# A change to a kernel

A Trainium2 kernel in raw Bass. Each change is traced through the code before it is run; then its result is given, and at the end why.

## The inputs

From the reference program:

~~~python
D_MODEL = 1024
BATCH = 1
SEQ = 1024
DEPTH = 2
DEC_BATCH = 8
DEC_SEQ = 1
PAST_LEN = 4096
PAGE_SIZE = 128
MIX_W = D_MODEL
MLA_V = 128
MLA_W = D_MODEL // 2
MLA_HEADS = MLA_W // MLA_V
MLA_NOPE = 128
MLA_ROPE = 64
MLA_QK = MLA_NOPE + MLA_ROPE
Q_LORA = (3 * D_MODEL) // 8
KV_LORA = D_MODEL // 4
ROPE_THETA = 10000.0
ATTN_SCALE = MLA_QK ** -0.5
Q_BLOCK = 128
RWKV_W = D_MODEL // 4
RWKV_HEAD = 64
RWKV_HEADS = RWKV_W // RWKV_HEAD
DECAY_LORA = 64
ICLR_LORA = 64
SHIFT_W = 3 * RWKV_W + DECAY_LORA + ICLR_LORA
GN_EPS = 64e-5
GM_W = D_MODEL // 4
GM_GROUPS = 4
GM_GROUP_W = GM_W // GM_GROUPS
CHUNK = 128
IN_SPLITS = (Q_LORA, KV_LORA, MLA_ROPE, MLA_W, SHIFT_W, RWKV_W, GM_W, GM_W, GM_W)
IN_W = Q_LORA + KV_LORA + MLA_ROPE + MLA_W + SHIFT_W + RWKV_W + 3 * GM_W
RMS_EPS = 1e-6
kernel_name = "hybrid_mla_rwkv7_gmlp_step"
F32 = jnp.float32
~~~

The reference program's inputs, by name, type and shape:

~~~text
x_prompt: float32 [1, 1024, 1024]
x_sample: float32 [8, 1, 1024]
c_prompt: float32 [1, 1024]
c_sample: float32 [8, 1024]
cache_ckv: float32 [2, 320, 128, 256]
cache_kpe: float32 [2, 320, 128, 64]
page_table: int32 [8, 32]
state_wkv: float32 [2, 8, 4, 64, 64]
state_shift: float32 [2, 8, 896]
w_ada: float32 [2, 1024, 3072]
b_ada: float32 [2, 3072]
norm_pre_g: float32 [2, 1024]
norm_post_g: float32 [2, 1024]
w_in: float32 [2, 1024, 3136]
q_norm_g: float32 [2, 384]
kv_norm_g: float32 [2, 256]
w_uq: float32 [2, 384, 4, 192]
w_uk: float32 [2, 256, 4, 128]
w_uv: float32 [2, 256, 4, 128]
rw_mu: float32 [2, 896]
rw_w0: float32 [2, 256]
rw_w_decay_up: float32 [2, 64, 256]
rw_a0: float32 [2, 256]
rw_w_a_up: float32 [2, 64, 256]
rw_k_k: float32 [2, 256]
rw_k_a: float32 [2, 256]
rw_r_k: float32 [2, 4, 64]
rw_lnx_g: float32 [2, 256]
rw_lnx_b: float32 [2, 256]
gm_ln_g: float32 [2, 256]
gm_ln_b: float32 [2, 256]
gm_w_s: float32 [2, 4, 128, 128]
gm_b_s: float32 [2, 4, 128]
w_out: float32 [2, 1024, 1024]
~~~

## The kernel

This version passes the check below. Parts that the changes do not touch are left out, as marked.

~~~python
import itertools
from contextlib import ExitStack
import numpy as np
import concourse.bass as bass
from concourse import mybir
F32 = mybir.dt.float32
I32 = mybir.dt.int32
ALU = mybir.AluOpType
ACT = mybir.ActivationFunctionType
AX = mybir.AxisListType
P = 128
D = 1024
KT = D // P
S = 1024
NS = 8
T = S + NS
# ... lines 17 to 20 left out
NV_ = 68
# ... lines 22 to 28 left out
HT, QT = T // 2, T // 4
V_BADA, V_PRE, V_POST, V_QN, V_MU, V_W0, V_A0, V_KK, V_KA, V_RK, V_LG, V_LB, V_W00, V_B0 = (
# ... lines 31 to 38 left out
NCONST = C_ROPE + 9 * 96
BLOCKS = ([(f"q{i}", i * 128, 128) for i in range(3)]
# ... lines 41 to 47 left out
KVC0, KVW = 384, 320
# ... lines 49 to 81 left out
def bass_hybrid_trunk(nc, a):
    with ExitStack() as ctx:
# ... lines 84 to 86 left out
        def sem(name):
            if name not in made:
                made[name] = ctx.enter_context(nc.semaphore(name))
            return made[name]
# ... lines 91 to 94 left out
        PB = ctx.enter_context(nc.psum_tensor("PB", [P, 8, 512], F32))
        R0 = sb("R0", [P, 8 * T])
        R1 = sb("R1", [P, 4096])
        RB = sb("RB", [P, 25792])
        R2, R3 = RB[:, 0:10 * T], RB[:, 10 * T:10 * T + 15416]
        R4 = sb("R4", [P, 7 * (T + 1)])
        WUQ = sb("WUQ", [P, 2304])
        CST = sb("CST", [P, NCONST])
        cT = sb("cT", [P, KT, 9])
        vec = sb("vec", [P, NV_])
        modT = sb("modT", [P, 24, 9])
        sc1 = sb("sc1", [P, KT, 9])
# ... lines 107 to 121 left out
        ident = CST[:, C_ID:C_ID + P]
# ... lines 123 to 126 left out
        hT = R2[:, 0:8 * T].rearrange("p (k t) -> p k t", t=T)
        xt = RB[:, 8 * T:8 * T + 9 * D].rearrange("p (t d) -> p t d", d=D)
        ring = R1[:, 0:4096].rearrange("p (s k c) -> p s k c", s=4, c=P)
        pT = R4[:].rearrange("p (j t) -> p j t", t=T + 1)
        ada = [R4[:, 0:2048], R4[:, 2048:4096], R4[:, 4096:6144], RB[:, 19520:21568], RB[:, 21568:23616],
               RB[:, 23616:25664]]
        gwt = [R0[:, 1024 * k:1024 * (k + 1)] for k in range(4)] + [R4[:, 1024 * k:1024 * (k + 1)] for k in range(3)] + [R4[:, 5976:7000]]
        grw = R4[:, 6232:6488]
        cP = lnb[:].rearrange("p (k m) -> p k m", m=32)
# ... lines 136 to 139 left out
        wkv_in = R4[:, 3096:3096 + 2560].rearrange("p (k c) -> p k c", c=KVW)
# ... lines 141 to 150 left out
        kvraw = R3[:, 10312:10312 + 9 * KVW].rearrange("p (t c) -> p t c", c=KVW)
# ... lines 152 to 157 left out
        ss = small[:, 0:9]
        ms = small[:, 9:18]
        rx = small[:, 18:27]
        mhalf = small[:, 27:60]
        ORD = [0, 1, 2, 3, 4, 5, 8, 6, 7]
        rows = lambda t: P if t < NT else NS
        LAST = ORD[8]
        EDGE = ["s_vec", "s_mw0", "s_mw1", "s_mw2", "s_mw3", "s_x", "s_xh", "shift_full", "mw_used", "am_done", "mt_full", "mod_ready",
                "ss_done", "ms_ready", "rx_ready", "xn_ready", "tr_full", "tr_act", "tr_dve", "cp_ready", "s_y0", "s_y1", "s_y2",
                "om_full", "om_done", "mn_full", "mn_done", "cs_done", "vr_full", "ve_done", "sd_done", "gn_done", "o_full", "os_done",
                "om_ready", "or_ready", "ot_done", "y_done", "s_wo0", "s_wo1", "s_wo2", "s_wo3", "s_wo4", "s_gate", "s_or", "s_uv", "clear_done"]
        s_c = sem("s_c")
        edge = [sem(n) for n in EDGE]
        s_vec, s_x, s_xh = sem("s_vec"), sem("s_x"), sem("s_xh")
        s_mw = [sem(f"s_mw{k}") for k in range(4)]
        shift_full = sem("shift_full")
        mw_used = sem("mw_used")
        am_done = sem("am_done")
        mt_full = sem("mt_full")
        mod_ready = sem("mod_ready")
        ss_done = sem("ss_done")
        ms_ready = sem("ms_ready")
        rx_ready = sem("rx_ready")
        xn_ready = sem("xn_ready")
        tr_full = sem("tr_full")
        tr_act = sem("tr_act")
        tr_dve = sem("tr_dve")
        cp_ready = sem("cp_ready")
        win_in = [sem(f"win_in{i}") for i in range(4)]
        s_wkv = sem("s_wkv")
        s_gw = sem("s_gw")
        am = WUQ[:, 256:768]
        TB = (0, 1, 6, 7)
        def vectors(sp, m):
            sp.dma_start(vec[:], a["vecs"][m:m + 1].rearrange("o p c -> (o p) c")).then_inc(s_vec, 16)
        def shift_weights(sp, m, k, to):
# ... lines 194 to 199 stand in the diff
                sp.dma_start(gwt[k], a["w_ada"][m:m + 1, :, k, 2048:3072].rearrange("o p c -> (o p) c")).then_inc(s_gw, 16)
            for i in range(2, 4):
                sp.dma_start(ring[:, i], a["w_in"][m:m + 1, :, i].rearrange("o p k c -> (o p) k c")).then_inc(win_in[i], 16)
        def shifts(pe, k, w):
            for n in range(4):
                mm = pe.matmul(PB[32 * n:32 * n + 32, 5, :], cP[:, k, :], w[:, n * 512:(n + 1) * 512],
                               start=(k == 0), stop=(k == KT - 1), skip_group_check=True)
            return mm
        def turn_rows(pe, hf, k):
            for j in range(4):
                tr = pe.transpose(PB[:, TB[k % 4], j * P:(j + 1) * P], xt[:, hf * 4 + j, k * P:(k + 1) * P], ident)
            tr.then_inc(tr_full, 1)
        def turn_sample(pe):
            for k in range(KT):
                pe.transpose(PB[:, 4, k * NS:(k + 1) * NS], xt[0:NS, NT, k * P:(k + 1) * P], ident[0:NS, 0:NS])
        def turn_modulation(pe):
            pe.wait_ge(am_done, 1)
            for j in range(4):
                mt = pe.transpose(PB[:, 5, j * P:(j + 1) * P], am[:, j * P:(j + 1) * P], ident)
            mt.then_inc(mt_full, 1)
        def modulate(dve):
            dve.wait_ge(s_vec, 16)
            dve.wait_ge(mt_full, 1)
            dve.tensor_tensor(modT[:, 0:16, :].rearrange("p (c j) x -> p c j x", j=4),
                              PB[:, 5, :].rearrange("p (j c x) -> p c j x", j=4, c=4)[:, :, :, 0:9],
                              vec[:, 0:16].rearrange("p (c j) -> p c j", j=4).unsqueeze(3).broadcast_to([P, 4, 4, 9]), ALU.add)
            dve.drain()
            dve.scalar_tensor_tensor(sc1[:], modT[:, 8:16, :], 1.0,
                                     vec[:, V_PRE:V_PRE + 8].unsqueeze(2).broadcast_to([P, 8, 9]),
                                     ALU.add, ALU.mult).then_inc(mod_ready, 1)
            dve.drain()
        def sample_modulated(dve):
            hs = hT[:, :, S:T]
            dve.tensor_tensor(hs, PB[:, 4, 0:64].rearrange("p (k c) -> p k c", c=NS), sc1[:, :, 1:9], ALU.mult)
            dve.drain()
            dve.tensor_tensor(hs, hs, modT[:, 0:8, 1:9], ALU.add)
# ... lines 236 to 335 stand in the diff
            def dram(name):
                ap = a[name][lay]
                names = " ".join("abcdef"[:len(ap.shape) - 2])
                return ap.rearrange(f"o p {names} -> (o p) {names}")
            gate_full = sem("gate_full")
            gate_done = sem("gate_done")
            s_w = sem("s_w")
            s_wuq = sem("s_wuq")
            s_sh = sem("s_sh")
            big_full = sem("big_full")
            big_free = sem("big_free")
            sm_full = sem("sm_full")
            sm_free = sem("sm_free")
# ... lines 349 to 415 left out
            svlo = R4[0:NS, 6 * (T + 1):6 * (T + 1) + 1024]
            svhi = prb[0:NS]
            qtmp = R0[:, 6 * T:6 * T + 1024].rearrange("p (s w c) -> p s w c", s=2, w=2)
            kv8 = R4[:, 5656:5656 + KVW]
            ssr = R4[:, 5976:5976 + 256]
            gv8 = R0[:, 4 * T:4 * T + 256]
            pick8 = CST[:, C_I32 + 24:C_I32 + 32]
            last32 = slice(T - 32, T)
            qdup = R0[0:NS, 7 * T:7 * T + 512].rearrange("p (h w c) -> p h w c", h=H, w=2)
            zt = R1[:, 2048:2560].rearrange("p (s f t) -> p s f t", s=2, f=2)
            big = [f"qn{i}" for i in range(4)] + [f"k{i}" for i in range(4)]
            sml = [("kv", t) for t in range(9)] + [("kvs", 0), ("gt", 0), ("ssq", 0), ("sst", 0), ("qp", 0)] \
# ... lines 428 to 430 left out
            smlno = {n: i for i, n in enumerate(sml)}
            blkno = {n: i for i, (n, _, _) in enumerate(BLOCKS)}
            rows = lambda t: P if t < NT else NS
            cols = lambda t: slice(t * P, t * P + rows(t))
            chunk = lambda c: slice(c * CH, (c + 1) * CH)
            pairbank = lambda x, s: PB[:, 3 * s + x, 0:QT]
            def part(b, hf, s):
                n, lo = BLOCKS[b][0], hf * HT + s * QT
                f = int(n[-1])
                if n[0] == "q":
                    return qd[:, f, lo:lo + QT]
                if n[0] == "g":
                    return mixT[:, f, lo:lo + QT]
# ... lines 444 to 449 stand in the diff
            jobno = {x: j for j, x in enumerate(JOBS)}
            jobbank = lambda j: PB[:, 6 + (len(sml) + j) % 2, :]
            lastjob = lambda n: jobno[("gv", 7)] if n[:2] == "gv" else jobno[(n, 2)]
            NI = NT * H
            NU = NI // 2
            NSM = NU // 2
            prob = R0[:, 4 * T:4 * T + 2048]
            probT = [x.rearrange("p (j e c) -> p j e c", e=2, c=P) for x in (R0[:, 6 * T:6 * T + 2048], RB[:, 8 * T:8 * T + 2048])]
            A1, A2, A3 = (RB[:, o:o + 2 * T].rearrange("p (f t) -> p f t", f=2) for o in (19600, 21664, 23728))
            A13 = RB[:, 19600:19600 + 6 * T].rearrange("p (v f t) -> p v f t", v=3, f=2)
            X = RB[:, 15464:15464 + 4 * T].rearrange("p (i t) -> p i t", t=T)
            uT = RB[:, 8 * T:10 * T].rearrange("p (f t) -> p f t", t=T)
            DT = Y = RB[:, 13400:13400 + 2 * T].rearrange("p (f t) -> p f t", t=T)
# ... lines 463 to 476 left out
            UN = [(w, f, c) for w in ("w", "ss", "a", "bo") for f in range(2) for c in range(3)]
# ... lines 478 to 545 left out
            with nc.Block() as block:
                @block.sync
                def _(sp):
                    sp.dma_start(wuq, dram("w_uq")).then_inc(s_wuq, 16)
                    sp.dma_start(kvg, a["kv_norm_g"][lay].broadcast_to([P, KVL])).then_inc(s_w, 16)
# ... lines 551 to 554 left out
                    sp.dma_start(lng, a["gm_ln_g"][lay].broadcast_to([P, 256])).then_inc(s_w, 16)
                    for f in range(2):
                        for g in range(2):
                            sp.dma_start(bsB[g * 64:(g + 1) * 64, f, :],
                                         a["gm_b_s"][lay, 2 * f + g].broadcast_to([64, P])).then_inc(s_w, 16)
                    for i in range(4, len(BLOCKS)):
# ... lines 561 to 565 left out
                        sp.dma_start(ring[:, i % 4], dram("w_in")[:, i]).then_inc(win_in[i % 4], 16)
                        if i == 5:
                            sp.dma_start(lnb[:], a["gm_ln_b"][lay].broadcast_to([P, 256])).then_inc(s_w, 16)
                        if i == 2 * NPAIR - 1:
                            sp.wait_ge(ckv_fin, 9)
                            sp.dma_start(a["ckv"][lay, 0:S].rearrange("o (t p) c -> p (o t) c", p=P), kvraw[:, 0:NT, 0:KVL]).then_inc(s_out, 16)
                            sp.dma_start(a["ckv"][lay, S:T].rearrange("o p c -> (o p) c"), kvraw[0:NS, NT, 0:KVL]).then_inc(s_out, 16)
# ... lines 573 to 575 left out
                        if i == 2 * NPAIR + 3:
                            sp.dma_start(wuk, dram("w_uk")).then_inc(s_wkv, 16)
                            sp.dma_start(wuv, dram("w_uv")).then_inc(s_wkv, 16)
# ... lines 579 to 598 left out
                def _(pe):
# ... lines 600 to 602 left out
                    def free_small(*n):
                        if smlno[n] >= 2:
                            pe.wait_ge(sm_free, smlno[n] - 1)
                    def product(w, b, x, s, first):
                        for k in range(4):
                            mm = pe.matmul(pairbank(x, s), w[:, k, :], b[:, k, s * QT:(s + 1) * QT], start=(first and k == 0), stop=(k == 3),
                                           skip_group_check=True)
                        return mm
                    def pair(m):
                        i, j = 2 * m, 2 * m + 1
                        W0, W1 = ring[:, i % 4], ring[:, j % 4]
                        pe.wait_ge(win_in[i % 4], 16 * (i // 4 + 1))
# ... lines 615 to 628 left out
                            product(W1[:, 0:4], T3, 1, s, False).then_inc(st_full, 1)
                        if m == 0:
                            pe.wait_ge(gate_done, 1)
                        for s in range(2):
                            if m:
                                pe.wait_ge(st_dve, 10 * m - 1 + s)
                            product(S1, T1, 2, s, True).then_inc(st_full, 1)
                        pe.wait_ge(win_in[j % 4], 16 * (j // 4 + 1))
                        for s in range(2):
                            pe.wait_ge(st_dve, 10 * m + 3 + s)
                            product(W1[:, 4:8], T4, 1, s, False).then_inc(st_full, 1)
                        pe.wait_ge(sum_done, 2 * m + 3)
                        for s in range(2):
                            pe.wait_ge(st_dve, 10 * m + 5 + s)
# ... lines 643 to 653 stand in the diff
                                               start=(k < 4), stop=(k >= 4), skip_group_check=True)
                        mm.then_inc(sm_full, 1)
                    def squares():
                        free_small("ssq", 0)
                        pe.wait_ge(qg_done, 3)
                        for k in range(3):
                            for c in range(4):
                                pe.matmul(smlbank("ssq", 0)[32 * c:32 * c + 32, 0:256], ones[:, 0:32], qsq[:, k, c * 256:(c + 1) * 256],
                                          start=(k == 0), stop=(k == 2), skip_group_check=True)
                        for k in range(3):
                            mm = pe.matmul(smlbank("ssq", 0)[:, 256:256 + NS], ones, qsq[:, k, S:T], start=(k == 0), stop=(k == 2),
                                           skip_group_check=True)
                        mm.then_inc(sm_full, 1)
                    pe.wait_ge(s_gw, 16 * KT)
                    for k in range(KT):
                        for c in range(4):
                            mm = pe.matmul(PB[32 * c:32 * c + 32, 5, 0:256], cP[:, k, :], gwt[k][:, c * 256:(c + 1) * 256],
                                           start=(k == 0), stop=(k == KT - 1), skip_group_check=True)
                    mm.then_inc(gate_full, 1)
                    def gate_turn():
                        free_small("gt", 0)
                        pe.wait_ge(gate_done, 1)
                        for j in range(2):
                            mm = pe.transpose(smlbank("gt", 0)[:, j * P:(j + 1) * P], grw[:, j * P:(j + 1) * P], ident)
                        mm.then_inc(sm_full, 1)
                    def sample_latents():
                        free_small("kvs", 0)
                        pe.wait_ge(rows8_done, 1)
                        pe.matmul(smlbank("kvs", 0)[0:NS, 0:KVW], pick8, kv8, start=True, stop=True).then_inc(sm_full, 1)
# ... lines 683 to 728 left out
                    for t in range(9):
# ... lines 730 to 734 left out
                        pe.transpose(smlbank("kt", t)[:, 2 * P:2 * P + rows(t)], kpeo[0:rows(t), t, :],
                                     ident[0:rows(t), 0:rows(t)]).then_inc(sm_full, 1)
                    pe.wait_ge(s_w, 16 * 11)
                    pe.wait_ge(s_wkv, 16 * 3)
                    pe.wait_ge(sm_free, smlno[("kt", 8)] + 1)
# ... lines 740 to 785 left out
                    def project(j, hf):
                        n, c = JOBS[j]
                        if hf == 0:
                            if j < 2:
                                pe.wait_ge(sm_free, len(sml) - 1 + j)
                            else:
                                pe.wait_ge(pj_free[j % 2], j // 2)
                            if c == 0 and n != "gvs":
                                for i in ([blkno["gv0"], blkno["gv1"]] if n == "gv" else [blkno[n]]):
                                    pe.wait_ge(win_in[i % 4], 16 * (i // 4 + 1))
# ... lines 796 to 848 left out
                    def outputs(u):
# ... lines 850 to 854 left out
                        pe.matmul(PB[:, 5, P:2 * P], vv[:, i + 1, h * P:(h + 1) * P], probT[u % 2][:, i + 1, 1, :],
                                  start=False, stop=True, skip_group_check=True).then_inc(pv_full, 1)
# ... lines 857 to 894 left out
                    def sample_state():
# ... lines 896 to 899 left out
                        src = [A3[:, 0], A3[:, 1], q_(2), q_(3), A1[:, 0], A1[:, 1], A2[:, 0], A2[:, 1], decs[:, 0], decs[:, 1], q_(4), q_(5)]
# ... lines 901 to 922 left out
                def _(act):
# ... lines 924 to 928 left out
                    def first(m):
                        for s in range(2):
                            act.wait_ge(st_full, 14 * m + 1 + s)
                            act.activation(part(2 * m + 1, 0, s), pairbank(0, s), ACT.Identity).then_inc(st_act, 1)
                    def whole(m):
                        for s in range(2):
                            act.wait_ge(st_full, 14 * m + 5 + s)
                            act.activation(part(2 * m, 0, s), pairbank(0, s), ACT.Identity).then_inc(st_act, 1)
                    def after(m):
# ... lines 938 to 941 left out
                        for b in (2 * m, 2 * m + 1):
                            n = BLOCKS[b][0]
                            f = int(n[-1])
                            if n[0] == "q":
                                act.activation(qsq[:, f, :], qd[:, f, :], ACT.Square)
                                act.activation(qd[:, f, :], qd[:, f, :], ACT.Identity, scale=vec[:, V_QN + f:V_QN + f + 1]).then_inc(qg_done, 1)
# ... lines 948 to 952 left out
                    act.activation(grw, PB[:, 5, 0:256], ACT.Identity).then_inc(gate_done, 1)
# ... lines 954 to 963 left out
                    for h in range(H):
                        full(f"qn{h}")
                        act.activation(qT[:, h, :].rearrange("p (c t) -> p c t", c=3), bigbank(f"qn{h}"), ACT.Identity).then_inc(big_free, 1)
                    for h in range(H):
                        full(f"k{h}")
                        b = 3 * (bigno[f"k{h}"] % 2)
                        act.activation(kT[:, h, :].rearrange("p (c t) -> p c t", c=2), PB[:, b:b + 2, :], ACT.Identity).then_inc(big_free, 1)
# ... lines 971 to 996 left out
                    def turned(n):
# ... lines 998 to 1000 left out
                        for j in range(0, i + 1, 4):
                            act.wait_ge(pt_full, ptc(n) + j // 4 + 1)
                            w = min(4, i + 1 - j)
                            act.activation(probT[u % 2][:, j:j + w, n % 2, :], PB[:, tbank(n, j), 0:w * P].rearrange("p (j c) -> p j c", c=P),
                                           ACT.Identity).then_inc(pt_done, 1)
                    def unit(w, f, c):
# ... lines 1007 to 1013 left out
                        else:
                            to, v = (X, V_W0) if w == "w" else (A2, V_A0)
                            act.activation(to[:, f, chunk(c)], x, ACT.Sigmoid, bias=vec[:, v + f:v + f + 1]).then_inc(rr_done, 1)
                    def chunk_factors(f, part):
                        if part == 1:
                            act.activation(X[:, f, 0:S], X[:, f, 0:S], ACT.Exp, scale=-KAPPA).then_inc(ea_done, 1)
                            return
                        act.wait_ge(cm_done, f + 1)
                        act.activation(X[:, 2 + f, 0:S], X[:, f, 0:S], ACT.Exp, scale=KAPPA).then_inc(ea_done, 1)
# ... lines 1023 to 1026 left out
                    for what, n, x in plan:
# ... lines 1028 to 1039 left out
                        elif what == "sq":
                            act.wait_ge(mx_done, 2 + n)
                            act.activation(A2[:, n, :], q_(2 + n), ACT.Square, scale=vec[:, V_KK + n:V_KK + n + 1]).then_inc(ts_done, 1)
# ... lines 1043 to 1046 left out
                        elif what == "sv":
                            act.wait_ge(sv_full, 1)
                            act.activation(svlo.rearrange("p (j c) -> p j c", c=512), PB[0:NS, 0:2, :], ACT.Identity)
                            act.activation(svhi, PB[0:NS, 2, :], ACT.Identity).then_inc(sv_done, 1)
# ... lines 1051 to 1053 left out
                def _(pool):
# ... lines 1055 to 1057 left out
                    pool.tensor_tensor(rkv, mskv, mhalf[:, 0:9], ALU.pow).then_inc(pw_done, 1)
                    pool.wait_ge(pw_ask, 2)
                    pool.tensor_tensor(rq, msq, mhalf[:, 0:16], ALU.pow).then_inc(pw_done, 1)
# ... lines 1061 to 1071 left out
                    pool.tensor_tensor(rv, vve, mhalf[:, 0:9], ALU.pow).then_inc(pw_done, 1)
# ... lines 1073 to 1105 left out
                def _(dve):
                    def full(*n):
                        dve.wait_ge(sm_full, smlno[n] + 1)
                    def weight_sums(m):
                        i, j = 2 * m, 2 * m + 1
                        W0, W1 = ring[:, i % 4], ring[:, j % 4]
                        dve.wait_ge(win_in[i % 4], 16 * (i // 4 + 1))
                        dve.wait_ge(win_in[j % 4], 16 * (j // 4 + 1))
# ... lines 1114 to 1117 left out
                    def last_sum(m):
                        dve.drain()
                        dve.tensor_tensor(S4, ring[:, 2 * m % 4, 4:8], S2, ALU.subtract).then_inc(sum_done, 1)
# ... lines 1121 to 1141 left out
                        if m + 1 < NPAIR:
                            last_sum(m + 1)
                    dve.memset(kvraw[:, 8, :], 0.0)
                    for t in range(9):
                        if t == 0:
                            dve.tensor_tensor(T1, B12, B11, ALU.subtract)
                        elif t == 2:
                            dve.tensor_tensor(T2, B22, T1, ALU.subtract)
                        elif t == 4:
                            dve.tensor_tensor(T3, B22, B12, ALU.subtract)
                        elif t == 6:
                            dve.tensor_tensor(T4, B21, T2, ALU.subtract).then_inc(sum_done, 1)
                        elif t == 7:
# ... lines 1155 to 1161 stand in the diff
                            dve.drain().then_inc(rows8_done, 1)
                    last_sum(0)
                    for m in range(NPAIR):
                        pair(m)
                        if m == 0:
                            full("kvs", 0)
                            dve.tensor_copy(kvraw[0:NS, NT, :], smlbank("kvs", 0)[0:NS, 0:KVW]).then_inc(sm_free, 1)
                            dve.drain().then_inc(kv_done, 1)
                            full("gt", 0)
                            dve.tensor_tensor(modT[:, 16:24, :].rearrange("p (c j) x -> p c j x", j=2),
                                              smlbank("gt", 0)[:, 0:256].rearrange("p (j c x) -> p c j x", j=2, c=4)[:, :, :, 0:9],
                                              vec[:, 16:24].rearrange("p (c j) -> p c j", j=2).unsqueeze(3).broadcast_to([P, 4, 2, 9]), ALU.add).then_inc(sm_free, 1)
                        elif m == 1:
                            dve.wait_ge(sskv_done, 1)
                            dve.tensor_scalar(mskv, sskv, 1.0 / KVL, 1e-6, ALU.mult, ALU.add).then_inc(pw_ask, 1)
                        elif m == 2:
                            dve.wait_ge(s_w, 16 * 11)
                            dve.wait_ge(pw_done, 1)
                            for t in range(9):
                                n = rows(t)
                                dve.scalar_tensor_tensor(kvraw[0:n, t, 0:KVL], kvraw[0:n, t, 0:KVL], rkv[0:n, t:t + 1], kvg[0:n], ALU.mult, ALU.mult).then_inc(ckv_fin, 1)
                            full("ssq", 0)
                            dve.tensor_copy(ssr, smlbank("ssq", 0)[:, 0:256])
                            dve.tensor_scalar(msq[:, 8:16], smlbank("ssq", 0)[:, 256:256 + NS], 1.0 / QL, 1e-6, ALU.mult, ALU.add).then_inc(sm_free, 1)
                            dve.drain().then_inc(rows8_done, 1)
                        elif m == 3:
                            full("sst", 0)
                            dve.tensor_scalar(msq[:, 0:8].rearrange("p (c j) -> p c j", j=2),
                                              smlbank("sst", 0)[:, 0:256].rearrange("p (j c r) -> p c j r", j=2, c=4)[:, :, :, 0],
                                              1.0 / QL, 1e-6, ALU.mult, ALU.add).then_inc(sm_free, 1)
                            dve.drain().then_inc(pw_ask, 1)
                            dve.tensor_tensor(wsT[:], wsT[:], CST[:, C_IU:C_IU + P].unsqueeze(1).broadcast_to([P, 4, P]), ALU.mult)
                    def rotate(t):
# ... lines 1195 to 1205 left out
                        dve.tensor_tensor(B[:, :, 1], x[:, :, 0], r[:, 64:96].unsqueeze(1).broadcast_to([n, H, 32]), ALU.mult).then_inc(sm_free, 1)
# ... lines 1207 to 1213 left out
                    def turned(t):
# ... lines 1215 to 1218 left out
                        op.then_inc(sm_free, 1)
# ... lines 1220 to 1226 left out
                    for t in range(9):
# ... lines 1228 to 1232 left out
                        dve.tensor_copy(kpeT[:, cols(t)], k3[:, 2, 0:rows(t)]).then_inc(sm_free, 1)
                    dve.wait_ge(big_free, bigno["qn3"] + 1)
                    dve.tensor_tensor(qT[:, :, S:T], qT[:, :, S:T], rqs.unsqueeze(1).broadcast_to([P, H, NS]), ALU.mult).then_inc(qr_done, 1)
                    full("qabs", 0)
                    dve.tensor_copy(qabs[:].rearrange("p r (b h) -> p r h b", h=H),
                                    smlbank("qabs", 0)[:, 0:64].rearrange("p (r h b) -> p r h b", r=2, h=H)).then_inc(sm_free, 1)
                    full("qps", 0)
                    dve.tensor_tensor(qps[:].rearrange("p b h -> p h b"), smlbank("qps", 0)[:, 0:32].rearrange("p (h b) -> p h b", h=H),
                                      rqs.unsqueeze(1).broadcast_to([P, H, NS]), ALU.mult).then_inc(sm_free, 1)
                    for t in range(8):
                        if t == 2:
# ... lines 1244 to 1247 left out
                            dve.tensor_tensor(knx, B[0:32, 320:328], m8[0:32], ALU.mult).then_inc(sm_free, 1)
# ... lines 1249 to 1253 left out
                        dve.tensor_copy(vv[:, t, :], smlbank("v", t)).then_inc(sm_free, 1)
# ... lines 1255 to 1279 left out
                    def maxima(n):
                        i = IB(n)
                        dve.wait_ge(sc_full, n - n % 2 + 2)
                        src = sbank(n)
# ... lines 1284 to 1300 left out
                    def mix(j):
# ... lines 1302 to 1304 left out
                        dve.scalar_tensor_tensor(q_(j), DT[:, o % 2, :], vec[:, V_MU + j:V_MU + j + 1], q_(j), ALU.mult, ALU.add).then_inc(mx_done, 1)
# ... lines 1306 to 1316 left out
                    def key_rate(f):
# ... lines 1318 to 1324 left out
                        dve.scalar_tensor_tensor(x, q_(f), vec[:, V_RK + f:V_RK + f + 1], q_(2 + f), ALU.mult, ALU.mult).then_inc(rk_done, 1)
# ... lines 1326 to 1343 left out
                    def log_decay(f):
# ... lines 1345 to 1354 left out
                        dve.tensor_tensor(x, x, cmid[:, f, :].unsqueeze(2).broadcast_to([P, NCH, HC]), ALU.subtract).then_inc(cm_done, 1)
# ... lines 1356 to 1445 left out
            s_uv = sem("s_uv")
            s_or = sem("s_or")
            s_wo = [sem(f"s_wo{i}") for i in range(5)]
# ... lines 1449 to 1528 left out
            with nc.Block() as block:
                @block.sync
                def _(sp):
# ... lines 1532 to 1538 left out
                    for q in range(4, 2 * NH):
# ... lines 1540 to 1545 left out
                        if q == 5:
                            for b in range(NS):
                                sp.dma_start(knB[4 * b:4 * b + 4], a["ckv"][lay, S + b:S + b + 1].rearrange("l p c -> (l p) c").broadcast_to([4, KVL])).then_inc(s_kn, 16)
# ... lines 1549 to 1555 left out
                    sp.dma_start(wo[:, 0], dram("w_out")[:, 0]).then_inc(s_wo[0], 16)
                    sp.wait_ge(kt_used, NB * (NH - 1))
                    sp.dma_start(wo[:, 1], dram("w_out")[:, 1]).then_inc(s_wo[1], 16)
                    sp.wait_ge(ta_done, NS)
                    sp.wait_ge(ak_done, NS)
                    sp.dma_start(wuv2, dram("w_uv")).then_inc(s_uv, 16)
# ... lines 1562 to 1566 left out
                def _(pe):
# ... lines 1568 to 1684 left out
                    for h, what, g in PE_PLAN:
# ... lines 1686 to 1690 left out
                        elif what == "S":
# ... lines 1692 to 1697 left out
                            for c in range(2):
                                for q in (0, 2, 1, 3):
                                    o = 2 * (q // 2) + c
                                    mm = pe.matmul(PB[qp[o], 2 * (h % 2) + q % 2, 0:256], Q4[qp[q], g, :], k[qp[q], c], start=(g == 0), stop=(g == NB - 1),
                                                   skip_group_check=True, tile_position=(32 * q, 32 * o))
# ... lines 1703 to 1725 left out
                        elif what == "WP":
                            pe.wait_ge(xe_done, NH - 1)
                            pe.wait_ge(s_wo[g], 16)
# ... lines 1729 to 1735 left out
                        elif what == "FC":
                            pe.wait_ge(ty_done, NS)
                            if g == 1:
                                pe.wait_ge(cb_done, 1)
                                pe.transpose(PB[0:1, 5, 0:P], m1, ident).then_inc(cb_full, 1)
                            elif g == 2:
                                pe.wait_ge(cb_done, 2)
                                pe.matmul(PB[:, 5, 256:257], g128, ones[0:1, 0:1], start=True, stop=True, skip_group_check=True).then_inc(cb_full, 1)
                            elif g == 4:
                                pe.wait_ge(s_gs, 16)
                                pe.wait_ge(cb_done, 4)
                                pe.matmul(PB[:, 5, 258:259], gsum, gl, start=True, stop=True, skip_group_check=True).then_inc(cb_full, 1)
# ... lines 1748 to 1753 left out
                def _(act):
                    def prepare(p, n):
# ... lines 1756 to 1778 left out
                        elif n == "Y5":
                            act.wait_ge(y_full, LEVELS * p + LEVELS)
                            act.activation(Tt[k][:, :, 32:64], B32, ACT.Identity)
                            act.activation(Tt[k][:, :, 0:32], Tc, ACT.Identity, scale=e0c).then_inc(ty_done, 1)
                        elif n[0] == "X":
                            act.wait_ge(x_full, LEVELS * p + int(n[1]))
                            act.activation(XX, B32, ACT.Identity).then_inc(x_done, 1)
                    def follow(p, n):
                        if n[0] == "Z":
                            i = 2 * p + int(n[1])
                            act.wait_ge(z_full, i + 1)
                            act.activation(Zs, PB[:, 6, 0:P].rearrange("p (f v) -> p f v", f=2), ACT.Identity).then_inc(z_done, 1)
                        elif n[0] == "U":
                            c = int(n[1])
                            act.wait_ge(uu_full, 2 * p + c + 1)
                            act.activation(nU[:, c], PB[:, 6, 0:P].rearrange("p (f v) -> p f v", f=2), ACT.Identity, scale=-1.0).then_inc(uu_done, 1)
                        elif n == "OO":
                            act.wait_ge(oo_full, p + 1)
                            act.activation(A3[:, :, p * P:(p + 1) * P], PB[:, 6, 0:2 * P].rearrange("p (f t) -> p f t", f=2), ACT.Identity).then_inc(oo_done, 1)
                    for h, what, g in ACT_PLAN:
# ... lines 1799 to 1803 left out
                        elif what == "EX":
# ... lines 1805 to 1807 left out
                            act.activation(prb.rearrange("p (s q c) -> p q s c", s=8, q=2), sc_(h).rearrange("p q (s c) -> p q s c", s=8),
                                           ACT.Exp, bias=nmb, scale=SCALE, accum_out=L16[:, h:h + 1]).then_inc(xe_done, 1)
# ... lines 1810 to 1818 left out
                        elif what == "GT":
                            act.wait_ge(sv_io, 32)
                            act.wait_ge(gr_full, 1)
                            act.activation(grows, PB[:, 7, 0:256], ACT.Identity).then_inc(gr_done, 1)
                        elif what == "RT":
                            act.activation(sm2[:, 152:153], ones[:, 0:1], ACT.Sqrt)
                        elif what == "FC" and g == 3:
                            act.wait_ge(cb_done, 3)
                            act.activation(fw, mxo, ACT.Exp, bias=nM, scale=SCALE)
                            act.activation(eo, kn, ACT.Exp, bias=nM[0:32], scale=SCALE).then_inc(cb_exp, 1)
# ... lines 1829 to 1855 left out
                def _(dve):
# ... lines 1857 to 1873 left out
                    def prepare(p, n):
                        k = p % 2
                        B = PB[:, 5, :].rearrange("p (v d c) -> p v d c", v=2, d=4)
                        if n == "MA":
# ... lines 1878 to 1881 left out
                            dve.tensor_tensor(AbT[k], B[:, 1], mk[:, HC:].unsqueeze(1).broadcast_to([P, 4, HC]), ALU.mult).then_inc(ab_done, 1)
# ... lines 1883 to 2008 left out
            cols = lambda t: slice(t * P, t * P + rows(t))
# ... lines 2010 to 2012 left out
            with nc.Block() as block:
# ... lines 2014 to 2143 left out
                def _(act):
# ... lines 2145 to 2182 left out
                    if more:
# ... lines 2184 to 2188 left out
                        for hf in range(2):
                            for k in (0, 2, 4, 6):
                                act.wait_ge(tr_full, 8 * hf + k + 1)
                                act.activation(hT[:, k, 512 * hf:512 * hf + 512], PB[:, TB[k % 4], :], ACT.Identity,
                                               bias=modT[:, k, 0:1], scale=sc1[:, k, 0:1]).then_inc(tr_act, 1)
# ... lines 2194 to 2355 left out
~~~

## The check

Each version is built for the chip and then run in the instruction-level simulator with its race detector on. The run must end, and the outputs must be finite and agree with the reference within bounds. A version can fail by a data race, a semaphore race, a deadlock, NaN or inf, wrong values, a read of memory that it has not written, or a refusal by the build. The simulator fills memory that was never written with NaN and refuses most reads of bytes that still belong to an earlier tile.

## Change 1, to the kernel above

~~~diff
--- before.py
+++ after.py
@@ -194,6 +194,8 @@
             sp.dma_start(to, a["w_ada"][m:m + 1, :, k, 0:2048].rearrange("o p c -> (o p) c")).then_inc(s_mw[k // 2], 16)
         def first_weights(sp, m):
             sp.dma_start(wkv_in, a["w_kv"][m:m + 1].rearrange("o p (k c) -> (o p) k c", k=KT)).then_inc(s_wkv, 16)
+            other_weights(sp, m)
+        def other_weights(sp, m):
             for i in range(2):
                 sp.dma_start(ring[:, i], a["w_in"][m:m + 1, :, i].rearrange("o p k c -> (o p) k c")).then_inc(win_in[i], 16)
             for k in range(KT):
@@ -236,100 +238,179 @@
         def scaled_rows(dve, t):
             n = rows(t)
             dve.tensor_scalar(xt[0:n, t, :], xt[0:n, t, :], rx[0:n, t:t + 1], None, ALU.mult).then_inc(xn_ready, 1)
-        first_ada = ada + [R0[:, 4128:6176], R0[:, 6176:8224]]
+        first_ada = [R3[:, 0:2048], R3[:, 2048:4096], R3[:, 4096:6144], RB[:, 19520:21568], RB[:, 21568:23616], RB[:, 23616:25664],
+                     R0[:, 4128:6176], R0[:, 6176:8224]]
+        KB = (2, 3, 6, 7, 0, 1)
+        s_ident = sem("s_uv")
+        s_mv = [sem(f"s_wo{k}") for k in range(4)]
+        def half_weights(sp, k, h):
+            src = a["w_ada"][0:1, :, k, 0:2048].rearrange("o p (g c) -> (o p) g c", g=4)
+            sp.dma_start(first_ada[k].rearrange("p (g c) -> p g c", g=4)[:, h::2, :], src[:, h::2, :]).then_inc((s_mw, s_mv)[h][k // 2], 16)
+        def half_shifts(pe, k, h):
+            for s in range(2):
+                n = 2 * h + s
+                mm = pe.matmul(PB[32 * n:32 * n + 32, 5, :], cP[:, k, :], first_ada[k][:, (2 * s + h) * 512:(2 * s + h + 1) * 512],
+                               start=(k == 0), stop=(k == KT - 1), skip_group_check=True)
+            return mm
+        def half_turn(pe, h):
+            pe.wait_ge(am_done, h + 1)
+            for j in range(4):
+                mt = pe.transpose(PB[:, 5, j * P:(j + 1) * P], am[:, j * P:(j + 1) * P], ident)
+            mt.then_inc(mt_full, 1)
+        def half_modulate(dve, h):
+            ks = slice(4 * h, 4 * h + 4)
+            if h == 0:
+                dve.wait_ge(s_vec, 16)
+            dve.wait_ge(mt_full, h + 1)
+            dve.tensor_tensor(modT[:, 0:16, :].rearrange("p (s h j) x -> p h s j x", s=2, h=2)[:, h],
+                              PB[:, 5, :].rearrange("p (j c x) -> p c j x", j=4, c=4)[:, 2 * h:2 * h + 2, :, 0:9],
+                              vec[:, 0:16].rearrange("p (s h j) -> p h s j", s=2, h=2)[:, h].unsqueeze(3).broadcast_to([P, 2, 4, 9]), ALU.add)
+            dve.drain()
+            dve.scalar_tensor_tensor(sc1[:, ks, :], modT[:, 8 + 4 * h:12 + 4 * h, :], 1.0,
+                                     vec[:, V_PRE + 4 * h:V_PRE + 4 * h + 4].unsqueeze(2).broadcast_to([P, 4, 9]),
+                                     ALU.add, ALU.mult).then_inc(mod_ready, 1)
+            dve.drain()
+        def first_keys(pe, t):
+            for k in range(4):
+                pe.matmul(PB[:, KB[t], 0:KVW], hT[:, k, t * P:(t + 1) * P], wkv_in[:, k, :], start=(k == 0), stop=False, skip_group_check=True)
+        lo, hi = slice(0, 512), slice(512, S)
         with nc.Block() as block:
             @block.sync
             def _(sp):
                 sp.dma_start(cT[:], a["cT"]).then_inc(s_c, 16)
                 sp.dma_start(xt[:, 0:4, :], a["x_prompt"][0:512].rearrange("(t p) d -> p t d", p=P)).then_inc(s_x, 16)
-                sp.dma_start(CST[:], a["consts"]).then_inc(s_xh, 16)
+                sp.dma_start(CST[:], a["consts"]).then_inc(s_ident, 16)
                 sp.dma_start(xt[:, 4:8, :], a["x_prompt"][512:1024].rearrange("(t p) d -> p t d", p=P)).then_inc(s_xh, 16)
                 sp.dma_start(xt[0:NS, NT, :], a["x_sample"]).then_inc(s_xh, 16)
                 for k in range(KT):
-                    if k == 6:
-                        vectors(sp, 0)
-                    shift_weights(sp, 0, k, first_ada[k])
-                sp.wait_ge(mw_used, 1)
-                first_weights(sp, 0)
+                    half_weights(sp, k, 0)
+                vectors(sp, 0)
+                sp.dma_start(wkv_in, a["w_kv"][0:1].rearrange("o p (k c) -> (o p) k c", k=KT)).then_inc(s_wkv, 16)
+                for k in range(KT):
+                    half_weights(sp, k, 1)
+                other_weights(sp, 0)
             @block.tensor
             def _(pe):
                 pe.wait_ge(cp_ready, 1)
-                for k in range(4):
-                    if k % 2 == 0:
-                        pe.wait_ge(s_mw[k // 2], 32)
-                    mm = shifts(pe, k, first_ada[k])
-                mm.then_inc(mw_used, 1)
-                pe.wait_ge(s_xh, 48)
+                pe.wait_ge(s_ident, 16)
                 pe.wait_ge(xn_ready, 4)
                 for k in range(KT):
                     if k >= 4:
-                        pe.wait_ge(tr_act, k - 3)
+                        pe.wait_ge(tr_dve, k - 3)
                     turn_rows(pe, 0, k)
-                pe.wait_ge(s_mw[2], 32)
-                shifts(pe, 4, first_ada[4])
-                shifts(pe, 5, first_ada[5])
+                for k in range(KT):
+                    if k % 2 == 0:
+                        pe.wait_ge(s_mw[k // 2], 32)
+                    mm = half_shifts(pe, k, 0)
+                mm.then_inc(shift_full, 1)
+                half_turn(pe, 0)
                 pe.wait_ge(xn_ready, 9)
+                turn_sample(pe)
                 for k in range(KT):
                     if k < 4:
-                        pe.wait_ge(tr_act, 5 + k)
-                    elif k % 2 == 0:
-                        pe.wait_ge(tr_act, 9 + (k - 4) // 2)
+                        pe.wait_ge(tr_act, 1 + k)
                     else:
-                        pe.wait_ge(tr_dve, 1 + (k - 5) // 2)
+                        pe.wait_ge(tr_act if k % 2 == 0 else tr_dve, 5 + (k - 4) // 2)
                     turn_rows(pe, 1, k)
-                turn_sample(pe)
-                pe.wait_ge(s_mw[3], 32)
-                shifts(pe, 6, first_ada[6])
-                shifts(pe, 7, first_ada[7]).then_inc(shift_full, 1)
-                turn_modulation(pe)
+                pe.wait_ge(s_wkv, 16)
+                pe.wait_ge(tr_act, 8)
+                pe.wait_ge(tr_dve, 8)
+                first_keys(pe, 0)
+                first_keys(pe, 1)
+                for k in range(4):
+                    if k % 2 == 0:
+                        pe.wait_ge(s_mv[k // 2], 32)
+                    half_shifts(pe, k, 1)
+                pe.wait_ge(tr_act, 10)
+                pe.wait_ge(tr_dve, 10)
+                first_keys(pe, 2)
+                for k in range(4, KT):
+                    if k % 2 == 0:
+                        pe.wait_ge(s_mv[k // 2], 32)
+                    mm = half_shifts(pe, k, 1)
+                mm.then_inc(shift_full, 1)
+                first_keys(pe, 3)
+                half_turn(pe, 1)
+                first_keys(pe, 4)
+                first_keys(pe, 5)
             @block.vector
             def _(dve):
                 dve.memset(small[:, 0:27], 1.0)
                 dve.memset(small[:, 27:60], -0.5)
+                dve.memset(am, 0.0)
                 dve.memset(cP, 0.0)
                 dve.drain().then_inc(ms_ready, 1)
                 dve.wait_ge(ss_done, 1)
                 dve.tensor_copy(cP[:, :, 0:9], cT[:]).then_inc(cp_ready, 1)
                 dve.wait_ge(ss_done, 2)
-                dve.tensor_scalar(ms, ss, 1.0 / D, 1e-6, ALU.mult, ALU.add).then_inc(ms_ready, 1)
+                dve.tensor_scalar(ms[:, 0:4], ss[:, 0:4], 1.0 / D, 1e-6, ALU.mult, ALU.add).then_inc(ms_ready, 1)
                 dve.wait_ge(rx_ready, 1)
-                for t in ORD:
+                for t in range(4):
                     scaled_rows(dve, t)
-                for k in (1, 3, 5, 7):
+                for k in range(4):
+                    dve.wait_ge(tr_full, 1 + k)
+                    dve.tensor_copy(hT[:, k, lo], PB[:, TB[k % 4], :]).then_inc(tr_dve, 1)
+                dve.wait_ge(ss_done, 3)
+                dve.tensor_scalar(ms[:, 4:9], ss[:, 4:9], 1.0 / D, 1e-6, ALU.mult, ALU.add).then_inc(ms_ready, 1)
+                dve.wait_ge(rx_ready, 2)
+                for t in range(4, 9):
+                    scaled_rows(dve, t)
+                half_modulate(dve, 0)
+                for k in (1, 3):
                     dve.wait_ge(tr_full, 9 + k)
-                    dve.tensor_copy(hT[:, k, 512:S], PB[:, TB[k % 4], :]).then_inc(tr_dve, 1)
-                modulate(dve)
-                dve.wait_ge(tr_act, 12)
-                for k in (1, 3, 5, 7, 6):
+                    dve.tensor_scalar(hT[:, k, hi], PB[:, TB[k % 4], :], sc1[:, k, 0:1], modT[:, k, 0:1], ALU.mult, ALU.add).then_inc(tr_dve, 1)
+                for k in (1, 3):
+                    dve.tensor_scalar(hT[:, k, lo], hT[:, k, lo], sc1[:, k, 0:1], modT[:, k, 0:1], ALU.mult, ALU.add).then_inc(tr_dve, 1)
+                for k in (5, 7):
+                    dve.wait_ge(tr_full, 9 + k)
+                    dve.tensor_copy(hT[:, k, hi], PB[:, TB[k % 4], :]).then_inc(tr_dve, 1)
+                dve.tensor_copy(hT[:, :, S:T], PB[:, 4, 0:64].rearrange("p (k c) -> p k c", c=NS))
+                half_modulate(dve, 1)
+                dve.wait_ge(tr_act, 4)
+                for k in (5, 7):
                     dve.tensor_scalar(hT[:, k, 0:S], hT[:, k, 0:S], sc1[:, k, 0:1], modT[:, k, 0:1], ALU.mult, ALU.add)
-                sample_modulated(dve)
+                hs = hT[:, :, S:T]
+                dve.tensor_tensor(hs, hs, sc1[:, :, 1:9], ALU.mult)
+                dve.drain()
+                dve.tensor_tensor(hs, hs, modT[:, 0:8, 1:9], ALU.add)
             @block.gpsimd
             def _(pool):
                 pool.wait_ge(ms_ready, 2)
-                pool.tensor_tensor(rx, ms, mhalf[:, 0:9], ALU.pow).then_inc(rx_ready, 1)
+                pool.tensor_tensor(rx[:, 0:4], ms[:, 0:4], mhalf[:, 0:4], ALU.pow).then_inc(rx_ready, 1)
+                pool.wait_ge(ms_ready, 3)
+                pool.tensor_tensor(rx[:, 4:9], ms[:, 4:9], mhalf[:, 4:9], ALU.pow).then_inc(rx_ready, 1)
             @block.scalar
             def _(act):
                 act.wait_ge(s_c, 16)
                 act.activation(cT[:], cT[:], ACT.Silu).then_inc(ss_done, 1)
                 act.wait_ge(ms_ready, 1)
                 act.wait_ge(s_x, 16)
-                for t in ORD:
+                for t in range(9):
                     if t == 4:
-                        act.wait_ge(s_xh, 48)
+                        act.wait_ge(s_xh, 32)
                     n = rows(t)
                     sq = act.activation((RB[0:n, t * D:(t + 1) * D] if t < NT else RB[0:n, 17472:17472 + D]), xt[0:n, t, :], ACT.Square, accum_out=ss[0:n, t:t + 1])
-                sq.then_inc(ss_done, 1)
-                for k in range(KT):
+                    if t in (3, 8):
+                        sq.then_inc(ss_done, 1)
+                for k in range(4, KT):
                     act.wait_ge(tr_full, 1 + k)
-                    act.activation(hT[:, k, 0:512], PB[:, TB[k % 4], :], ACT.Identity).then_inc(tr_act, 1)
-                for k in (0, 2, 4, 6):
+                    act.activation(hT[:, k, lo], PB[:, TB[k % 4], :], ACT.Identity).then_inc(tr_act, 1)
+                act.wait_ge(shift_full, 1)
+                act.activation(am[0:64], PB[0:64, 5, :], ACT.Identity).then_inc(am_done, 1)
+                act.wait_ge(mod_ready, 1)
+                for k in (0, 2):
                     act.wait_ge(tr_full, 9 + k)
-                    act.activation(hT[:, k, 512:S], PB[:, TB[k % 4], :], ACT.Identity).then_inc(tr_act, 1)
-                act.wait_ge(shift_full, 1)
-                act.activation(am, PB[:, 5, :], ACT.Identity).then_inc(am_done, 1)
-                act.wait_ge(mod_ready, 1)
+                    act.activation(hT[:, k, hi], PB[:, TB[k % 4], :], ACT.Identity, bias=modT[:, k, 0:1], scale=sc1[:, k, 0:1]).then_inc(tr_act, 1)
+                for k in (0, 2):
+                    act.activation(hT[:, k, lo], hT[:, k, lo], ACT.Identity, bias=modT[:, k, 0:1], scale=sc1[:, k, 0:1]).then_inc(tr_act, 1)
+                for k in (4, 6):
+                    act.wait_ge(tr_full, 9 + k)
+                    act.activation(hT[:, k, hi], PB[:, TB[k % 4], :], ACT.Identity).then_inc(tr_act, 1)
+                act.wait_ge(shift_full, 2)
+                act.activation(am[64:128], PB[64:128, 5, :], ACT.Identity).then_inc(am_done, 1)
+                act.wait_ge(mod_ready, 2)
                 act.drain()
-                for k in (0, 2, 4):
+                for k in (4, 6):
                     act.activation(hT[:, k, 0:S], hT[:, k, 0:S], ACT.Identity, bias=modT[:, k, 0:1], scale=sc1[:, k, 0:1])
         for layer in range(DEPTH):
             lay = slice(layer, layer + 1)
@@ -444,6 +525,7 @@
                 return pT[:, f, 1 + lo:1 + lo + QT]
             bigbank = lambda n: PB[:, 3 * (bigno[n] % 2):3 * (bigno[n] % 2) + 3, 0:CH]
             smlbank = lambda *n: PB[:, 6 + smlno[n] % 2, :]
+            kvbank = lambda t: PB[:, KB[t], 0:KVW] if layer == 0 and t < len(KB) else smlbank("kv", t)[:, 0:KVW]
             JOBS = [("gv", 8), ("gvs", 0)] + [("gv", t) for t in range(8)] \
                 + [(f"rw{i}", c) for i in range(1, 7) for c in range(3)] \
                 + [(n, c) for n in ("gg0", "gg1", "gu0", "gu1", "rg0", "rg1") for c in range(3)]
@@ -643,11 +725,13 @@
                             product(S4, B22, 2, s, False).then_inc(st_full, 1)
                     pe.wait_ge(s_wkv, 16)
                     for t in range(9):
-                        free_small("kv", t)
-                        for k in range(KT):
+                        begun = layer == 0 and t < len(KB)
+                        if not begun:
+                            free_small("kv", t)
+                        for k in range(4 if begun else 0, KT):
                             if t < NT:
-                                mm = pe.matmul(smlbank("kv", t)[:, 0:KVW], hT[:, k, cols(t)], wkv_in[:, k, :],
-                                               start=(k == 0), stop=(k == KT - 1))
+                                mm = pe.matmul(kvbank(t), hT[:, k, cols(t)], wkv_in[:, k, :],
+                                               start=(k == 0), stop=(k == KT - 1), skip_group_check=True)
                             else:
                                 g = 32 * (k % 4)
                                 mm = pe.matmul(smlbank("kv", t)[g:g + 32, 0:KVW], hT[:, k, last32], wkv_in[:, k, :],
@@ -1155,7 +1239,7 @@
                             weight_sums(0)
                         full("kv", t)
                         if t < NT:
-                            dve.tensor_copy(kvraw[:, t, :], smlbank("kv", t)[:, 0:KVW]).then_inc(sm_free, 1)
+                            dve.tensor_copy(kvraw[:, t, :], kvbank(t)).then_inc(sm_free, 1)
                             dve.drain().then_inc(kv_done, 1)
                         else:
                             dve.tensor_copy(kv8, smlbank("kv", t)[:, 0:KVW]).then_inc(sm_free, 1)
~~~

### Trace

1. The hunks in order.
 - `first_weights` is split: `wkv_in` first, then `other_weights` (ring slots 0 to 3, `gwt`).
 - `first_ada` becomes three slices of `R3`, three of `RB` and two of `R0`. `KB`, `s_ident` (named `s_uv`) and `s_mv` (named `s_wo0` to `s_wo3`) are new, as are the half helpers on bank 5, `am`, `modT` and `sc1`, and `first_keys` on banks 2, 3, 6, 7, 0, 1.
 - Sync: constants move to `s_ident`, the weights arrive in two halves, and the wait on `mw_used` goes.
 - Tensor, vector, gpsimd and scalar: the opening is reordered around two halves, with new counts for `tr_act`, `tr_dve`, `ss_done`, `ms_ready`, `rx_ready`, `am_done`, `mt_full` and `mod_ready`.
 - Layer code: `kvbank`, the `begun` loop and the vector copy.

2. Addresses of the new weight slots come first. T = 1032, so 8T = 8256 and 10T = 10320. The line `R2, R3 = RB[:, 0:10 * T], RB[:, 10 * T:10 * T + 15416]` puts `R3` column 0 at `RB` column 10320. The new `first_ada` slots are therefore:
 - k=0: RB 10320 to 12368
 - k=1: RB 12368 to 14416
 - k=2: RB 14416 to 16464
 - k=3, 4, 5: RB 19520 to 25664
 - k=6, 7: R0 4128 to 8224

3. Who else lives there? `xt = RB[:, 8 * T:8 * T + 9 * D]` covers RB 8256 to 17472. Row tile t starts at 8256 + 1024t, so tile 2 is 10304 to 11328, tile 3 is 11328 to 12352, tile 4 is 12352 to 13376, and tile 7 ends at 16448. Slots 0 to 2 thus lie inside `xt`, over tiles 2 to 7 and the first 16 columns of tile 8. In the old list these slots were `R4[:, 0:2048]` and its two followers, a different tensor.

4. Are the two uses separated in time? The sync queue issues `xt[:, 0:4, :]` on `s_x`, then the constants, then `xt[:, 4:8, :]` and the sample rows on `s_xh`, and then at once `half_weights(sp, k, 0)` for k = 0 to 7. No `sp.wait_ge` stands in the new sync body. For k=0, h=0 the `h::2` groups are 0 and 2, so columns 0 to 512 and 1024 to 1536 of the slot are written: RB 10320 to 10832, inside tile 2, and RB 11344 to 11856, inside tile 3. Those bytes are also destinations of the first x DMA. The Trainium skill, under DMA: Bandwidth & Descriptors, states that two DMAs through the same queue are not ordered in their writes and that only the completion semaphore orders them. Two writes of the same bytes therefore stand unordered.

5. Do the readers of `xt` add to it? Scalar waits `s_x` 16 and runs `Square` on `xt[0:n, 2, :]`; vector runs `scaled_rows(dve, 2)` in place; the tensor engine transposes tiles 0 to 3 after `xn_ready` 4. None of these is waited for by the sync queue before the k=0 weights. The tensor engine also reads `first_ada[0]` after `s_mw[0]` 32, long after `scaled_rows` may have written over its columns. The weight DMA conflicts with the scalar read, the vector write and the transposes alike. Could an omitted line rebind `R3`? `kvraw = R3[:, 10312:10312 + 9 * KVW]`, at 20632 to 23512 of RB, agrees with the printed definition, so the printed lines show the overlap.

6. The second halves, h=1, fill groups 1 and 3: for k=0, RB 10832 to 11344 and 11856 to 12368. They too go out without a wait, while the tensor engine may still be turning rows of tiles 2 to 7. It is the same fault a second time.

7. Does `wkv_in` at R4 3096 to 5656 meet a weight slot now? The slots have left `R4`, and `gwt` in R4 takes 0 to 3072 and 5976 to 7000. In R0, `gwt` takes 0 to 4096, below 4128. These early loads do not touch the weight slots, so dropping `mw_used` is sound for them.

8. Square scratch against `hT`: tiles 0 to 3 write RB 0 to 4096 before `ss_done` 2, and the vector copies of `lo` for k = 0 to 3 end at 3096 + 512 = 3608. Tiles 4 to 7 write 4096 to 8192 later, clear of those copies. The `hi` write for k=3 reaches 4120, but vector has waited `ss_done` 3 by then. This suspicion ends there.

9. Counts on `tr_dve` and `tr_act`. Vector gives 4 for the `lo` copies, 2 for `hi` of k=1, 3, 2 for `lo` of k=1, 3 and 2 for k=5, 7: 10. Scalar gives 4, 2, 2, 2: 10. The tensor waits of 8 come after all modulated values of k = 0 to 3, which `first_keys` reads. The waits for k=4 to 7 in the second turn are 5, 5, 6, 6: k=4 needs scalar's read of bank 0 for k=0 (count 5), k=5 vector's read of bank 1 (count 5), and 6 and 7 likewise. Those hold.

10. Bank 5: half 0 writes partitions 0 to 63, scalar reads them, `half_turn` follows `am_done` 1, and `half_modulate(0)` reads before vector's `tr_dve` 8. The next `half_shifts` waits for 8, so vector is done with the bank. The upper half of `am` is zeroed by `dve.memset(am, 0.0)` before the first turn. `first_keys` on banks 6, 7, 0, 1 starts only after both counts reach 10 for tile 2, when k=4 to 7 have been read out. No conflict is found there.

11. Cross-engine reads of `hT`: scalar rescales `hT[:, 0, lo]`, which vector wrote; `mod_ready` 1 comes later on vector, after `drain`. Vector's k=5, 7 `lo` part comes from scalar and is covered by `tr_act` 4. The layer code's `begun` loop continues with k = 4 to 7 and `start=False`; whether anything writes those banks between is partly in omitted lines.

12. Weighing: the semaphore counts and banks close, but weight slots 0 to 2 share bytes with the live `xt`, with unordered DMA writes from the very start of the program on every schedule. Corrupted activations and wrong values would also follow, but the race detector meets the conflict first. The forecast is a data race.

Verdict before the run: it fails with a data race (chance of passing: 4 in 100).

### Result

The version failed with a data race.

~~~text
RaceCondition: Single-core race (core 0)
WRITE(RB) without proper synchronization with prior op WRITE(RB) that updates s_x to 16, but this WRITE only waited on s_x >= 0. Both are SDMA packets (numbered per (queue, engine) ring, over the whole run, in the order their producers registered them): prior is packets on HWDGE queue of SP (qSPDynamicHW) engines 0,1,2,3,4,5,6,7,8,9,10,11,12,13,14,15 (#1 on engine 0); current is packets on HWDGE queue of SP (qSPDynamicHW) engines 0,1,2,3,4,5,6,7,8,9,10,11,12,13,14,15 (#5 on engine 0): same ring (engine 0), but no packet from #1 up to (not including) #5 carries DMB or WB, and a bit on the later [cut]
Prior Instruction I-53 :  SP DMACopy out=[dt.float32@RB_set+8256:[[25792, 128], [1024, 4], [1, 1024]]] in=[dt.float32@in_x_prompt_set:[[1024, 128], [131072, 4], [1, 1024]]] queue=qSPDynamicHW mode=Copy oob_is_err=True cce_op=AluOpType.bypass single_packet=False ant_dge_precooked=True  update:S[s_x]+=16
Current Instruction I-57 :  SP DMACopy out=[dt.float32@RB_set+10320:[[25792, 128], [1024, 2], [1, 512]]] in=[dt.float32@in_w_ada_set:[[24576, 128], [1024, 2], [1, 512]]] queue=qSPDynamicHW mode=Copy oob_is_err=True cce_op=AluOpType.bypass single_packet=False ant_dge_precooked=True  update:S[s_mw0]+=16
~~~

## Trying a fix

Step 4 found this. Prior I-53 fills `xt[:, 0:4, :]` from `RB` column 8256 on `s_x`; current I-57 writes weight slot 0 at 10320 on `s_mw0`, having waited for `s_x` >= 0. The message is cut. Slots 0 to 2 need columns outside `xt`.

~~~diff
--- before.py
+++ after.py
@@ -239,5 +239,5 @@
             n = rows(t)
             dve.tensor_scalar(xt[0:n, t, :], xt[0:n, t, :], rx[0:n, t:t + 1], None, ALU.mult).then_inc(xn_ready, 1)
-        first_ada = [R3[:, 0:2048], R3[:, 2048:4096], R3[:, 4096:6144], RB[:, 19520:21568], RB[:, 21568:23616], RB[:, 23616:25664],
+        first_ada = [R4[:, 0:2048], R1[:, 0:2048], R1[:, 2048:4096], RB[:, 19520:21568], RB[:, 21568:23616], RB[:, 23616:25664],
                      R0[:, 4128:6176], R0[:, 6176:8224]]
         KB = (2, 3, 6, 7, 0, 1)
@@ -289,4 +289,5 @@
                 for k in range(KT):
                     half_weights(sp, k, 1)
+                sp.wait_ge(mw_used, 1)
                 other_weights(sp, 0)
             @block.tensor
@@ -321,5 +322,6 @@
                     if k % 2 == 0:
                         pe.wait_ge(s_mv[k // 2], 32)
-                    half_shifts(pe, k, 1)
+                    mm = half_shifts(pe, k, 1)
+                mm.then_inc(mw_used, 1)
                 pe.wait_ge(tr_act, 10)
                 pe.wait_ge(tr_dve, 10)
~~~

The slots leave `xt` and miss `wkv_in`, which starts at `R4` column 3096. `gwt` and the ring reuse their bytes, so sync waits for `mw_used`, raised after both halves of k=0 to 3 are read. All loads the tensor engine needs first are already issued, so no cycle arises. Remaining risks are scalar's `lo` writes over its own `Square` scratch without a `drain`, and bank reuse in left-out layer lines. A pass is more likely than not. Chance of passing: 77 in 100.

The patched version failed with a data race.

~~~text
RaceCondition: Single-core race (core 0)
WRITE(RB) without proper synchronization with prior op WRITE(RB) which is Activation instruction #6, but this WRITE is only synchronized with Activation instructions through #5.
Prior Instruction I-334 : ACT Activation wait:S[s_xh]>=32 out=[dt.float32@RB_set+4096:[[25792, 128], [1, 1024]], dt.float32@small_set+4:[[232, 128], [1, 1]]] in=[dt.float32@RB_set+12352:[[25792, 128], [1, 1024]], 0, 1, 0] func=ActivationFunctionType.Square 
Current Instruction I-340 : ACT Activation wait:S[tr_full]>=5 out=[dt.float32@RB_set+4128:[[25792, 128], [1, 512]]] in=[dt.float32@PB_set:[[4096, 128], [1, 512]], 0, 1, 0] func=ActivationFunctionType.Identity  update:S[tr_act]++1
~~~

### A second try, on top of the first

The first fault is gone: the weight slots no longer write into `xt`, and a second fault that it hid now shows. Prior I-334 is scalar's `Square` of row tile 4, with input at 12352 = 8256 + 4 * 1024 and scratch `RB` 4096 to 5120. It is activation #6: one `Silu`, then tiles 0 to 4. Current I-340 writes `hT[:, 4, lo]`, `RB` 4128 to 4640. Its wait, `tr_full` >= 5, leads through `xn_ready` 4 only to `ss_done` 2, raised by tile 3, which is #5. The change split the squares, where formerly `ss_done` 2 covered all nine. Tiles 5 to 7 meet `lo` of k=5 to 7 likewise. Scalar has to finish its squares first; one `act.drain()` before that loop covers all four without delaying tiles 0 to 3 elsewhere.

~~~diff
--- before.py
+++ after.py
@@ -395,4 +395,5 @@
                     if t in (3, 8):
                         sq.then_inc(ss_done, 1)
+                act.drain()
                 for k in range(4, KT):
                     act.wait_ge(tr_full, 1 + k)
~~~

The drain places every `Square` write before the four `lo` writes, and it needs no signal from another engine, so it adds no cycle and changes no count. Scalar's later writes over scratch follow it; vector's `hi` writes wait for `ss_done` 3, and its `lo` copies stay within columns whose squares are done. What remains is the layer code: whether left-out lines keep banks 0 to 3 free until the vector copies of tiles 0 to 5 finish. A pass is likely. Chance of passing: 80 in 100.

The patched version passed the check.

The pass confirms that moving the slots and draining scalar together clear both reported faults in the simulator; the patched version was not run on a chip. It is a cure: weights and x no longer share bytes, and scalar's `lo` copies follow its squares. The restored `mw_used` wait gives up the early issue of the ring and `gwt` loads; the half-by-half opening stays. The `mw_used` handshake was not tested alone.

## Why change 1 failed

The Trainium skill's page DMA: Bandwidth & Descriptors gives the deciding rule: two DMAs on one queue are not ordered in their writes; the completion semaphore orders them. Before the change, slots 0 to 2 lay in `R4`, away from `xt`.

The second fault has its own rule in the check: on scalar, a write over bytes that an earlier scalar instruction wrote needs that instruction's completion, which issue order alone does not give. Before the change `ss_done` 2 stood for all nine squares, and every `lo` copy rested on it.

For the first fault a chip would be harmed: x and weights both need the bytes, and nothing holds the weight DMA until x is consumed. For the second, the message shows what the check asks for; no run here shows that a chip would let a `Square` write land after the `lo` copy's.

The trace in hindsight. The forecast was right for the reported cause: steps 2 to 4 decided it.

Step 8 had not earned "This suspicion ends there". It tested vector's `hT` writes but not scalar's own `lo` copies for k=4 to 7, which fall in the `Square` scratch of tiles 4 to 7. The first try's run shows that the check objects to exactly this, so "the semaphore counts and banks close" in step 12 did not clear the change of further faults.

Step 7 found no weight slot under the early loads. That held for the slots in `R3`; in the patched version `gwt` and the ring reuse slots 0 to 2, and the wait on `mw_used` is needed again.

Step 6's second overlap, of the h=1 halves, is absent from the patched version. Step 11 left the banks after `first_keys` open on omitted lines; the pass settles that for the simulator only.

To carry over. When a DMA destination moves to another slice of a shared buffer, reduce it to base columns and compare it with every view that is live between its issue and the last read of its data. For an overlap with an earlier DMA's write, the same queue is not enough: require that DMA to be known complete, as by a wait on its semaphore, directly or through an engine that has waited on it; where the earlier data are still to be read by an engine, require the last reader to be done as well. When one completion signal is split in two, recheck every access that relied on the whole, those of the same engine included.
